# A change to a kernel

A Trainium2 kernel in Tile. Each change is traced through the code before it is run; then its result is given, and at the end why.

## The inputs

From the reference program:

~~~python
D_MODEL = 1024
BATCH = 1
SEQ = 1024
DEPTH = 1
CHUNK = 64
Q_BLOCK = 128
SB_HEADS = 8
SB_HEAD_DIM = 64
SB_WIDTH = SB_HEADS * SB_HEAD_DIM
HG_HEADS = 4
HG_HEAD_DIM = 128
HG_WIDTH = HG_HEADS * HG_HEAD_DIM
N_BRANCH = 2
D_FF = 4 * D_MODEL
IN_COLS = 3 * SB_WIDTH + 4 * HG_WIDTH + N_BRANCH * D_MODEL
EPS = 1e-6
kernel_name = "hybrid_stickbreak_hgrn2_gated_merge"
_drawn_inputs = setup_inputs
def setup_inputs(seed: int = 0) -> dict:
    key = jax.random.key(seed)
    ks = jax.random.split(key, 14)
    f32 = jnp.float32
    def nrm(k, shape, fan_in):
        return jax.random.normal(k, shape, f32) * (fan_in ** -0.5)
    return {
        "x": jax.random.normal(ks[0], (BATCH, SEQ, D_MODEL), f32),
        "norm1_g": 1.0 + 0.05 * jax.random.normal(ks[1], (DEPTH, D_MODEL), f32),
        "w_in": nrm(ks[2], (DEPTH, D_MODEL, IN_COLS), D_MODEL),
        "b_gate": 0.05 * jax.random.normal(ks[3], (DEPTH, N_BRANCH * D_MODEL), f32),
        "lb_logits": 0.5 * jax.random.normal(ks[4], (DEPTH + 1, HG_WIDTH), f32),
        "hg_norm_g": 1.0 + 0.05 * jax.random.normal(ks[5], (DEPTH, HG_WIDTH), f32),
        "w_o_sb": nrm(ks[6], (DEPTH, SB_WIDTH, D_MODEL), SB_WIDTH),
        "w_o_hg": nrm(ks[7], (DEPTH, HG_WIDTH, D_MODEL), HG_WIDTH),
        "w_out": nrm(ks[8], (DEPTH, D_MODEL, D_MODEL), D_MODEL),
        "norm2_g": 1.0 + 0.05 * jax.random.normal(ks[9], (DEPTH, D_MODEL), f32),
        "w_ff1": nrm(ks[10], (DEPTH, D_MODEL, D_FF), D_MODEL),
        "w_ff2": nrm(ks[11], (DEPTH, D_FF, D_MODEL), D_FF),
        "final_g": 1.0 + 0.05 * jax.random.normal(ks[12], (D_MODEL,), f32),
    }
def setup_inputs(seed=0):
    import zlib
    import numpy as np
    out = dict(_drawn_inputs(seed))
    spreads = {}
    factors = {'b_gate': 6.422, 'lb_logits': 2.921, 'hg_norm_g': 3.533}
    for name, (base, spread) in spreads.items():
        noise = np.random.default_rng([zlib.crc32(name.encode()), seed]).standard_normal(out[name].shape)
        drawn = base * np.exp(spread * noise) if base else spread * noise
        out[name] = __import__('jax').numpy.asarray(drawn.astype(out[name].dtype))
    for name, factor in factors.items():
        out[name] = (out[name] * factor).astype(out[name].dtype)
    return out
~~~

## The kernel

This version passes the check below. Parts that the changes do not touch are left out, as marked.

~~~python
from collections import deque
from contextlib import ExitStack
import concourse.bass as bass
import concourse.tile as tile
from concourse import mybir
from concourse._compat import with_exitstack
from concourse.masks import make_identity
F32 = mybir.dt.float32
F32R = mybir.dt.float32r
I32 = mybir.dt.int32
U8 = mybir.dt.uint8
AF = mybir.ActivationFunctionType
# ... lines 13 to 16 left out
P = 128
T = 1024
D = 1024
NT = T // P
KT = D // P
# ... lines 22 to 29 left out
C_Q, C_K, C_V = 0, 512, 1024
C_F, C_I, C_QH, C_GH = 1536, 2048, 2560, 3072
# ... lines 32 to 50 left out
):
# ... lines 52 to 54 left out
    W_IN, W_OSB, W_OHG, W_OUT = w_in[0], w_o_sb[0], w_o_hg[0], w_out[0]
# ... lines 56 to 60 left out
    spool = ctx.enter_context(tc.tile_pool(name="slots", bufs=N_FULL))
    hpool = ctx.enter_context(tc.tile_pool(name="halves", bufs=N_HALF))
    wpool = ctx.enter_context(tc.tile_pool(name="wts", bufs=2))
    psum = ctx.enter_context(tc.tile_pool(name="psum", bufs=8, space=PSUM))
    def slot(name, dt=F32):
        return spool.tile([P, 1024], dt, tag="s", name=name)
# ... lines 67 to 70 left out
    def bank(name):
        return psum.tile([P, 512], F32, tag="p", name=name)
    class Lane:
        def __init__(self):
            self.ends = []
            self.last = None
            self.gates = ()
# ... lines 78 to 83 left out
    def open_block(name):
# ... lines 85 to 89 left out
        else:
            ends = lanes["main"].ends
            lane.gates += tuple(ends[-AHEAD : len(ends) - AHEAD + 1])
# ... lines 93 to 103 left out
    def load(dst, src):
        last_load[0] = after(nc.sync.dma_start(dst, src), last_load[0])
# ... lines 106 to 123 left out
    def hi_lo(h, l, src, hi_behind=None):
        after(hi_copy(h, src), hi_behind)
        return lo_sub(l, src, h)
# ... lines 127 to 132 left out
    warm = bank("warm")
    for _ in range(10):
        matmul(warm[:, 0:P], ident, ident, start=True, stop=True)
    expo = cpool.tile([P, NT], F32, tag="expo", name="expo")
# ... lines 137 to 155 left out
        for src, n in vectors[i:j]:
            load(prow[i][r0 : r0 + n, :], src.rearrange("(a b) -> a b", b=P))
            r0 += n
    def turn_vectors(i, j):
        c0, n = (sum(n for _, n in v) for v in (vectors[:i], vectors[i:j]))
        pt = bank(f"ppar{i}")
# ... lines 162 to 209 left out
    class Acts:
        def __init__(self, name):
            self.name = name
            self.t = {}
# ... lines 214 to 219 left out
        def mov(self, kt, half):
            h, l = self.t[half, kt // 2]
            c = (kt % 2) * 512
            return h[:, c : c + 512], l[:, c : c + 512]
        def stat(self, kt, tb):
            h, l = self.t[tb // 4, kt // 2]
            c = (kt % 2) * 512 + (tb % 4) * P
            return h[:, c : c + P], l[:, c : c + P]
    def norm_transpose(acts, half, b0, n):
        for kt in range(KT):
            hi, lo = acts.t.get((half, kt // 2)) or acts.make(half, kt // 2)
            cs = slice(kt % 2 * 512 + b0 * P, kt % 2 * 512 + (b0 + n) * P)
            pb = bank(f"xnt{half}{kt}_{b0}")[:, 0 : n * P]
            open_block("main")
            for b in range(n):
                transpose(
                    pb[:, b * P : (b + 1) * P], xt[4 * half + b0 + b][:, kt * P : (kt + 1) * P]
                )
            g = prm[:, G1 + kt : G1 + kt + 1]
# ... lines 239 to 250 left out
    class Quads:
        def __init__(self):
            self.raw, self.hl, self.s1 = {}, {}, {}
            self.later = deque()
        @staticmethod
        def part(t, pr, n):
            return t.rearrange("p (k t) -> p k t", k=2)[:, :, pr * P : (pr + n) * P]
        def turned(self, q, pr, src, name):
            self.banks = {}
            for kp in (0, 2, 1, 3) if q else range(4):
                if pr == 0:
                    self.raw[q, kp] = slot(f"{name}q{q}{kp}")
                self.banks[kp] = pb = bank(f"{name}t{q}{pr}{kp}")
                open_block("fill")
                for j in range(2):
                    for i in range(2):
                        kt, b = 2 * kp + j, 2 * j + i
                        transpose(
                            pb[:, b * P : (b + 1) * P],
                            src[4 * q + 2 * pr + i][:, kt * P : (kt + 1) * P],
# ... lines 271 to 283 left out
        def first_hi(self, pr, kps=range(4)):
            for kp in kps:
                i = 1 + kp // 2
                if (i, kp % 2) not in self.hl:
                    self.hl[i, kp % 2] = tuple(slot(f"sq{n_}{i}{kp % 2}", F32R) for n_ in "hl")
                h, l, r = (
                    self.part(t, 2 * pr, 2) for t in (*self.hl[i, kp % 2], self.raw[0, kp])
# ... lines 291 to 296 left out
        def split_hi(self, i, kp):
            self.hl[i, kp] = h, l = tuple(slot(f"sq{n_}{i}{kp}", F32R) for n_ in "hl")
            hi_copy(h, self.summed(i)[kp])
        def split_lo(self, i, kp):
            h, l = self.hl[i, kp]
# ... lines 302 to 337 left out
        def split(self, i, kp):
            self.split_hi(i, kp)
            self.split_lo(i, kp)
        def sum_form(self, i):
            for kp in range(2):
                self.split(i, kp)
        def form(self, i, k):
            h, l = self.hl[i, k // 2]
            c = (k % 2) * 512
            return h[:, c : c + 512], l[:, c : c + 512]
    class Unit:
        late = False
        roomy = ()
        def split_t(self, hi_behind=None):
            pass
        def __init__(self, name, pieces, wide=False):
            self.name = name
            self.pieces = pieces
            self.wide = wide
            self.raw = None
            self.hl = None
        def load(self, upto=None):
            self.raw = self.raw or []
            for i, dmas in list(enumerate(self.pieces))[len(self.raw) : upto]:
                if i in self.roomy:
                    r = slot(f"{self.name}r{i}")
                else:
                    r = wpool.tile([P, 1024], F32, tag="raw", name=f"{self.name}r{i}")
                for lo_c, n, src in dmas:
                    kt = src.shape[1]
                    dst = r.rearrange("p (k c) -> p k c", k=kt)
                    load(dst[:, :, lo_c : lo_c + n], src)
                self.raw.append(r)
        def split(self, upto=None, hi_behind=None):
            self.load(upto)
            self.hl = self.hl or []
            for i, r in list(enumerate(self.raw))[len(self.hl) : upto]:
                if self.wide:
                    h = slot(f"{self.name}h{i}", F32R)
                    l = slot(f"{self.name}l{i}", F32R)
                else:
                    h = wpool.tile([P, 1024], F32R, tag="whi", name=f"{self.name}h{i}")
                    l = wpool.tile([P, 1024], F32R, tag="wlo", name=f"{self.name}l{i}")
                after(hi_lo(h, l, r, hi_behind), last_lo[0])
                self.hl.append((h, l))
    def cols_unit(name, parts):
        dmas, c = [], 0
        for mat, c0, n in parts:
            dmas.append((c, n, mat[:, c0 : c0 + n].rearrange("(k p) c -> p k c", p=P)))
            c += n
        return Unit(name, [dmas])
    class Stream:
        def __init__(self):
            self.jobs = []
            self.pos = 0
            self.gen = None
        def add(self, units, body):
            self.jobs.append((units, body))
            return len(self.jobs)
        def _start(self):
# ... lines 398 to 404 stand in the diff
            return any(u.late for us, _ in self.jobs[self.pos + 1 : self.pos + 2] for u in us)
        def prefetch(self, behind=None):
            nxt = []
            for us, _ in self.jobs[self.pos + 1 :]:
                nxt += [u for u in us if u.hl is None]
                if len(nxt) >= 2:
                    break
            if nxt:
                nxt[0].split(hi_behind=behind or lanes["fill"].last)
                nxt[0].split_t(behind)
            if len(nxt) > 1:
                nxt[1].load()
        def step(self):
            if self.gen is None:
                if self.pos >= len(self.jobs):
                    return False
                self._start()
            open_block("fill")
            if next(self.gen, StopIteration) is StopIteration:
                self.gen = None
                self.pos += 1
            return True
        def advance(self, n, upto):
            for _ in range(n):
                if self.pos >= upto or not self.step():
                    return
        def finish(self, upto):
            while self.pos < upto:
                if not self.step():
                    return
    st = Stream()
    def three(ps, wh, wl, xh, xl, first, last, goes_on=False):
        matmul(ps, wh, xh, start=first, stop=False, skip_group_check=goes_on)
        matmul(ps, wh, xl, start=False, stop=False, skip_group_check=goes_on)
        matmul(ps, wl, xh, start=False, stop=last, skip_group_check=goes_on)
    def proj_half(ps, hl, mov, nk, half, wcol=lambda k: k * P, ts=slice(0, 512)):
        wh, wl = hl
        for kt in range(nk):
            c = wcol(kt)
            xh, xl = (t[:, ts] for t in mov(kt, half))
            three(ps, wh[:, c : c + P], wl[:, c : c + P], xh, xl, kt == 0, kt == nk - 1)
            if kt % 2 == 1:
                yield
    def proj_jobs(group, acts):
        def body():
            for half in range(2):
                if half == 1 and st.late_next():
                    st.prefetch()
                for name, unit, ep in group:
                    ps = bank(f"{name}_{half}")
                    yield from proj_half(ps, unit.hl[0], acts.mov, KT, half)
                    ep(ps, half)
        return st.add([u for _, u, _ in group], body)
    def token_steps(name, unit, acts, tbs, epilogue):
        for tb in tbs:
            ps = bank(f"{name}_{tb}")[:, 0:256]
            for kt in range(KT):
                sh, sl = acts.stat(kt, tb)
                wh, wl = unit.hl[kt // 4]
                cs = slice((kt % 4) * 256, (kt % 4 + 1) * 256)
                three(ps, sh, sl, wh[:, cs], wl[:, cs], kt == 0, kt == KT - 1)
                if kt == 3:
# ... lines 467 to 472 stand in the diff
            [
                [
                    (
                        0,
                        256,
                        mat[k * 512 : (k + 1) * 512, c0 : c0 + 256].rearrange(
                            "(k p) c -> p k c", p=P
                        ),
                    )
                ]
                for k in range(2)
            ],
            wide=True,
        )
    xn = Acts("xn")
    def norm1(tbs):
        for tb in tbs:
            t = xt[tb]
            r = token_rstd(t, f"n1_{tb}", slot(f"n1scr{tb}"))
            in_turn(
                "dve",
                nc.vector.tensor_scalar(out=t, in0=t, scalar1=r, scalar2=None, op0=ALU.mult),
            )
    vt, qk, osb = {}, {}, {}
    def v_epilogue(quad):
        def ep(ps, tb):
            if tb % 2 == 0:
                vt[quad, tb // 2] = slot(f"V{quad}_{tb // 2}", F32R)
            V = vt[quad, tb // 2].rearrange("p (t h s d) -> p t h s d", t=2, h=4, s=2)
            src = ps.rearrange("p (h d) -> p h d", h=4)
            hi_lo(V[:, tb % 2, :, 0, :], V[:, tb % 2, :, 1, :], src)
        return ep
    def v_stat(h, tb):
        c = ((tb % 2) * 4 + h % 4) * P
        return vt[h // 4, tb // 2][:, c : c + P]
    def qk_epilogue(h):
        def ep(ps, half):
            if half == 0:
                qk[h] = tuple(slot(f"{n}{h}", F32R) for n in ("QH", "QL", "KS"))
            QH, QL, KS = qk[h]
            cs = slice(half * 512, (half + 1) * 512)
            hi_copy(KS[0:64, cs], ps[64:128])
            hi_copy(QH[0:64, cs], ps[0:64])
            lo_sub(KS[64:128, cs], ps[64:128], KS[0:64, cs])
            last_lo[0] = lo_sub(QL[0:64, cs], ps[0:64], QH[0:64, cs])
# ... lines 518 to 538 stand in the diff
                    ts = slice(b0 * P, (b0 + n) * P)
                    yield from proj_half(ps[:, ts], u_qk.hl[0], xn.mov, KT, half, ts=ts)
                    if b0 + n == 4:
                        ep(ps, half)
# ... lines 543 to 556 stand in the diff
    lastsel, turn_lo = [None], [None]
    def scores(h, qb):
        open_block("main")
# ... lines 560 to 567 stand in the diff
                matmul(
                    z[:, :n],
                    Q[:, qb * P : (qb + 1) * P],
                    KS[:, s0 : s0 + n],
                    start=i == 0,
                    stop=i == 1,
                )
            c0, e = int(s0 == 0), m - (s0 + m == nk)
            nc.scalar.activation(
                rm[:, s0 + c0 - 1 : s0 + m - 1], z[:, c0:m], AF.Sigmoid, scale=-0.125
            )
            nc.scalar.activation(bt[:, s0 : s0 + e], z[:, :e], AF.Sigmoid, scale=0.125)
        lastsel[0] = nc.gpsimd.memset(bt[:, nk - 1 : nk], 0.0)
        zs[h, qb] = (bt, rm)
    bits = cpool.tile([P, 1024], U8, tag="bits", name="bits")
    nc.gpsimd.memset(bits, 0)
    nc.vector.tensor_copy(bits[:, 1024 - P - 1 : 1023], ident)
    def weights(h, qb):
        nk = (qb + 1) * P
        bt, rm = zs[h, qb]
        cut = qb == NT - 1
        parts = ((512, nk - 1), (0, 512)) if cut else ((0, nk - 1),)
        for i, (a, b) in enumerate(parts):
            rr = rm[:, a:b][:, ::-1]
            sc = nc.vector.tensor_tensor_scan(
                out=rr,
                data0=rr,
                data1=bits[:, 1024 - nk + a : 1024 - nk + b][:, ::-1],
                initial=rm[:, b : b + 1] if i else 0.0,
                op0=ALU.mult,
                op1=ALU.max,
            )
            if i == 1:
                after(sc, turn_lo[0])
            mul(bt[:, a:b], bt[:, a:b], rm[:, a:b])
    def turn(h, qb, between):
        open_block("main")
        bt, rm = zs.pop((h, qb))
        qc, par = qb // 2, qb % 2
        nkb = 2 * qc + 2
        if (h, qc) not in wTt:
            wTt[h, qc] = [
                tuple(
                    slot_n(f"wT{n}{h}_{qc}_{k0}", 256 * min(nkb - k0, 4), F32R).rearrange(
                        "p (k q) -> p k q", q=256
                    )
                    for n in "hl"
                )
                for k0 in range(0, nkb, 4)
            ]
        tiles = wTt[h, qc]
# ... lines 619 to 622 left out
        order = list(enumerate(tiles))
        for i, (th, tl) in order[::-1] if qb == NT - 1 else order:
# ... lines 625 to 627 left out
            if qb == NT - 1 and i == 0:
                between()
                open_block("main")
            pw = bank(f"pw{h}_{qb}_{i}")
            for kb in range(n):
                s0 = (4 * i + kb) * P
                transpose(pw[:, kb * P : (kb + 1) * P], bt[:, s0 : s0 + P])
# ... lines 635 to 639 left out
    def values(h, qc):
        open_block("main")
        tiles = wTt.pop((h, qc))
        nkb = 2 * qc + 2
        po = bank(f"po{h}_{qc}")[:, 0:256]
# ... lines 645 to 693 left out
    def i_job(h):
        unit = wide_unit(f"wi{h}", W_IN, C_I + h * P)
# ... lines 696 to 700 left out
        return st.add([unit], lambda: token_steps(f"pji{h}", unit, xn, range(NT), ep))
# ... lines 702 to 708 left out
    def hg_jobs(h, between=None):
# ... lines 710 to 712 left out
        ):
            u = cols_unit(f"w{key}{h}", [(W_IN, c0 + h * P, P)])
            j_hg[h] = proj_jobs([(f"pj{key}{h}", u, ep)], xn)
# ... lines 716 to 753 left out
    def hg_levels(h):
        dec, k, q = (hg[h, n] for n in ("pp", "k", "q"))
        sc = hg[h, "sc"] = slot(f"sc{h}")
        def scores_of(name, H):
            open_block("main")
            S = bank(name)
            for c in range(NT):
# ... lines 761 to 769 left out
        def pairs_of(name, n, *products):
# ... lines 771 to 773 left out
            pair_lo[0] = after(hi_lo(h_, l_, t), longest_lo[0])
            return name, n, h_, l_
        def sums_of(pairs):
# ... lines 777 to 779 left out
            for c0 in range(0, n, 512):
                S = bank(f"{name}_{c0}")
# ... lines 782 to 787 left out
        def lay(mask, S, H):
            right = sc.rearrange("p (c n two h) -> p c n two h", c=NT, two=2, h=H)[:, :, :, 1]
            m = blocks_of(mask, H)[:, :, 1].unsqueeze(1).to_broadcast([P, NT, P // (2 * H), H])
            nc.vector.copy_predicated(
                right, m, S.rearrange("p (c n h) -> p c n h", c=NT, h=H)
            )
        pairs = pairs_of(f"sd{h}", T, (k, q, 0))
        for _, cs in halves():
            mul(q[:, cs], q[:, cs], dec[:, cs])
        yield LEVEL_SHARE[0]
        for l in range(7):
# ... lines 799 to 803 left out
            if l == 0:
                pairs = pairs_of(
                    f"sl{h}_{l}", 512, (blocks_of(k, 1)[:, :, 0, 0], blocks_of(q, 1)[:, :, 1, 0], 0)
                )
            elif l == 1:
                kv, qv = blocks_of(k, 2)[:, :, 0], blocks_of(q, 2)[:, :, 1]
                pairs = pairs_of(
                    f"sl{h}_{l}",
# ... lines 812 to 814 left out
            elif l < 5:
                S = scores_of(f"sl{h}_{l}", H)
            else:
                open_block("main")
                S = bank(f"sl{h}_{l}")
                for i, s0 in enumerate(c * P + b for c in range(NT) for b in blocks):
                    matmul(
                        S[0:H, i * H : (i + 1) * H],
                        k[:, s0 : s0 + H],
                        q[:, s0 + H : s0 + 2 * H],
# ... lines 825 to 845 left out
            else:
                for i, b in enumerate(blocks):
                    src = S[0:H].rearrange("p (c b t) -> p c b t", c=NT, t=H)[:, :, i, :]
                    nc.scalar.copy(chunks(sc)[b : b + H, :, b + H : b + 2 * H], src)
            yield LEVEL_SHARE[1 + l]
    def hg_tail(h):
        dec, k, q, v, sc = (hg.pop((h, n)) for n in ("pp", "k", "q", "v", "sc"))
        o = ohg[h] = slot(f"o{h}")
        fc = small.tile([P, NT], F32, tag="fc", name=f"fc{h}")
# ... lines 855 to 857 left out
        for half in range(2):
            n = 4 - half
            pk = bank(f"pk{h}_{half}")
# ... lines 861 to 864 left out
        yield TAIL_SHARE[0]
        open_block("main")
        for half in range(2):
            pkv = bank(f"pkv{h}_{half}")
# ... lines 869 to 887 left out
        yield TAIL_SHARE[1]
        ons = []
        for half in range(2):
            open_block("main")
            po = bank(f"pho{h}_{half}")
# ... lines 893 to 906 left out
            yield TAIL_SHARE[2 + half]
        for half, cs in halves():
            open_block("main")
            pot = bank(f"pot{h}_{half}")
# ... lines 911 to 916 left out
            yield TAIL_SHARE[4 + half]
    class Split:
        def __init__(self, name):
            self.name = name
            self.t = {}
        def put(self, i, src, half_=None):
            if i not in self.t:
                self.t[i] = tuple(slot(f"{self.name}{n}{i}", F32R) for n in "hl")
            cs = slice(0, 1024) if half_ is None else slice(half_ * 512, (half_ + 1) * 512)
            h, l = self.t[i]
            hi_lo(h[:, cs], l[:, cs], src[:, cs])
        def mov(self, kt, half):
            h, l = self.t[kt]
# ... lines 930 to 938 left out
    def half(name, dt=F32):
        return hpool.tile([P, 512], dt, tag="h", name=name)
    def add(out, a, b):
        return dve(nc.vector.tensor_tensor(out=out, in0=a, in1=b, op=ALU.add))
    def sub(out, a, b):
        return dve(nc.vector.tensor_tensor(out=out, in0=a, in1=b, op=ALU.subtract))
    pd = [dram(f"pd{cb}", [P, 2, 512]) for cb in range(KT)]
    gd = [dram(f"gd{cb}", [P, 512]) for cb in range(KT)]
    yd = [dram(f"yd{cb}", [P, 2, 512]) for cb in range(KT)]
# ... lines 948 to 954 left out
    def out_weight_sums():
        b11, b12, b21, b22 = (out_block(i, j) for i in range(2) for j in range(2))
        for i, src in ((1, b11), (3, b12), (2, b22), (4, b21)):
            after(nc.gpsimd.dma_start(tw[i], src), lastsel[0])
            yield
        for i, src in ((1, b12), (3, b22), (2, tw[1]), (4, tw[2])):
            after(nc.gpsimd.dma_start(tw[i], src, accum_op=ALU.add), lastsel[0])
            yield
    def gate_bias(which, cb):
        return prm[:, BG + which * KT + cb : BG + which * KT + cb + 1]
# ... lines 965 to 967 left out
    class RawUnit(Unit):
        late = True
        def __init__(self, name, cols):
            dmas = [[(0, P, W_IN[:, cs].rearrange("(k p) c -> p k c", p=P))] for cs in cols]
            super().__init__(name, dmas)
        def split(self, upto=None, hi_behind=None):
            if self.hl is not None:
                return
            self.load()
            ra, rb = self.raw
            h, l = (
                wpool.tile([P, 1024], F32R, tag=t, name=f"{self.name}{t}") for t in ("whi", "wlo")
            )
            hi_lo(h, l, ra, hi_behind)
            sub(rb, ra, rb)
            sub(rb[:, 512:], rb[:, 512:], rb[:, 0:512])
            self.hl = [(h, l)]
        def split_t(self, hi_behind=None):
            if len(self.hl) == 1:
                t = slot(f"{self.name}t", F32R)
                self.hl.append((t[:, 0:512], t[:, 512:]))
                hi_lo(*self.hl[1], self.raw[1][:, 512:], hi_behind)
    def raw_job(name, cols, pd, c11, begin=None, middle=None):
        u = RawUnit(name, cols)
        def steps_of(ps, wt, w0, half_, k0, start):
            wh, wl = u.hl[wt]
            for k in range(4):
                c = (w0 + k) * P
                xh, xl = xn.mov(k0 + k, half_)
                three(
                    ps, wh[:, c : c + P], wl[:, c : c + P], xh, xl, start and k == 0, k == 3, True
                )
                if k % 2 == 1:
                    yield
        def body():
            p1, p14 = (half(f"{n}_{name}") for n in ("p1", "p14"))
            ps, p4 = bank(f"pga{name}"), bank(f"pgq{name}")
            if begin:
                begin()
            yield from steps_of(ps, 0, 0, 0, 0, True)
            copied = nc.scalar.copy(p1, ps)
            nc.scalar.dma_start(pd[:, 0, :], p1)
            if len(u.hl) == 1:
                u.split_t()
            st.prefetch(copied)
            yield from steps_of(p4, 1, 0, 1, 4, True)
# ... lines 1014 to 1017 left out
            yield from steps_of(ps, 0, 4, 0, 4, False)
            c11(ps)
        return st.add([u], body)
    def gate_job(cb):
# ... lines 1022 to 1024 left out
        def middle():
            if cb == 3 or cb == KT - 1:
                whole_input(1, int(cb == KT - 1))
# ... lines 1028 to 1033 left out
        cols = [gate_cols(w, cb) for w in range(2)]
        return raw_job(f"wga{cb}", cols, pd[cb], c11, begin, middle)
# ... lines 1036 to 1050 left out
    def whole_input(i, j):
        for kp in range(2):
            h, l = (t.bitcast(F32) for t in xn.t[i, 2 * j + kp])
            nc.gpsimd.dma_start(l, h, accum_op=ALU.add)
            whole[i, j, kp] = l
    def sum_forms():
        raw = whole
        def split(m, kp, src):
            forms[m, kp] = tuple(slot(f"gs{n}{m}{kp}", F32R) for n in "hl")
            hi_lo(*forms[m, kp], src)
        for j in range(2):
            whole_input(0, j)
        yield from range(WAIT)
        s1, s2 = {}, {}
        for kp in range(2):
# ... lines 1066 to 1069 left out
            yield
            sub(s2[kp], s1[kp], raw[0, 0, kp])
            yield
            split(6, kp, s2[kp])
            yield
        for kp in range(2):
            split(5, kp, s1[kp])
            yield
        for kp in range(2):
            s3 = slot(f"gs3{kp}")
            sub(s3, raw[0, 0, kp], raw[1, 0, kp])
            yield
            split(7, kp, s3)
            yield
        summed[0].load()
        summed[0].load_sums()
        for kp in range(2):
            s4 = slot(f"gs4{kp}")
            sub(s4, raw[0, 1, kp], s2[kp])
            yield
            split(3, kp, s4)
            yield
        yield from range(3)
        summed[0].split()
    def sb_job(cp):
        src = W_OSB[:, cp * 256 : (cp + 1) * 256].rearrange("(k p) c -> p k c", p=P)
        unit = Unit(f"wo0{cp}", [[(0, 256, src)]])
        def body():
            if cp == 0:
                side.append(sum_forms())
            for j in range(2):
                cb = 2 * cp + j
                if 1 < cb + 1 < KT:
                    load_g1(cb + 1)
                g1 = g1r[cb]
                for i, cs in halves():
                    ps = bank(f"pys{cb}_{i}")
                    for _ in proj_half(
                        ps, unit.hl[0], a_sb.mov, 4, i, lambda k: k * 256 + j * P
                    ):
                        next(side[0], None)
                        yield
# ... lines 1112 to 1118 left out
        return st.add([unit], body)
# ... lines 1120 to 1126 left out
    j_raw += [gate_job(cb) for cb in range(len(j_raw), KT)]
    j_sb = [sb_job(cp) for cp in range(4)]
    class SumPair:
        roomy = ()
        def tile(self, tag, name, dt=F32):
            if tag in self.roomy:
                return slot(name, dt)
            return wpool.tile([P, 1024], dt, tag=tag, name=name)
        def __init__(self, name, cols):
            self.cb = name
            self.cols = cols
        def load(self):
            cb = self.cb
            self.raw = [self.tile("raw", f"wg{cb}r{i}") for i in range(2)]
            for i, s_, which in ((0, 0, 0), (0, 1, 1), (1, 1, 1)):
                load(
                    self.raw[i][:, s_ * 512 : (s_ + 1) * 512].rearrange("p (k c) -> p k c", k=4),
                    W_IN[i * 512 : (i + 1) * 512, self.cols[which]].rearrange(
                        "(k p) c -> p k c", p=P
                    ),
                )
        def sums(self):
            r0, r1 = self.raw
            s0, s1 = slice(0, 512), slice(512, 1024)
            sub(r0[:, s0], r0[:, s1], r0[:, s0])
            sub(r1[:, s0], r1[:, s1], r0[:, s0])
            sub(r0[:, s1], r1[:, s1], r0[:, s1])
        def casts_hi(self):
            cb = self.cb
            r0, r1 = self.raw
            s0, s1 = slice(0, 512), slice(512, 1024)
            h, l = (self.tile(t, f"{t}g{cb}", F32R) for t in ("whi", "wlo"))
            self.lows = [(l, r1, h)]
            self.w = {6: (h[:, s0], l[:, s0]), 3: (h[:, s1], l[:, s1])}
            h, l = (slot(f"tg{n}{cb}", F32R) for n in "hl")
            self.lows.append((l, r0, h))
            self.w.update({5: (h[:, s0], l[:, s0]), 7: (h[:, s1], l[:, s1])})
# ... lines 1164 to 1168 left out
        def split(self, behind=None):
            self.sums()
            self.casts_hi()
            self.casts_lo(len(self.lows), behind)
        def product(self, i, ps, start):
            open_block("fill")
            wh, wl = self.w[i]
            for k in range(4):
# ... lines 1177 to 1179 left out
                three(ps, wh[:, ws], wl[:, ws], xh, xl, start and k == 0, k == 3, True)
        def x6(self):
            self.X = bank(f"gX{self.cb}")
# ... lines 1183 to 1185 left out
        def y5(self):
            self.Y = bank(f"gY{self.cb}")
# ... lines 1188 to 1200 left out
    class HgPair(SumPair):
        def __init__(self, j):
            self.j = j
            super().__init__(f"h{j}", [g_cols(2 * j + i) for i in range(2)])
# ... lines 1205 to 1230 left out
    class GatePair(SumPair):
        def __init__(self, cb):
            super().__init__(cb, [gate_cols(w, cb) for w in range(2)])
        def load(self):
            cb = self.cb
            super().load()
            self.wo = half(f"wor{cb}")
            load(
                self.wo.rearrange("p (k c) -> p k c", k=4),
                W_OHG[:, cb * P : (cb + 1) * P].rearrange("(k p) c -> p k c", p=P),
            )
# ... lines 1242 to 1246 left out
        def casts_hi(self):
            super().casts_hi()
            h, l = self.hg = tuple(half(f"wo{n}{self.cb}", F32R) for n in "hl")
            hi_copy(h, self.wo)
            self.lows.append((l, self.wo, h))
        def hg_product(self, i):
            open_block("fill")
            ps = bank(f"pyh{self.cb}_{i}")
# ... lines 1255 to 1277 left out
        def out(self, i, y):
            kp, j = self.cb // 2, self.cb % 2
            if self.cb < 4:
                if i == 0:
                    if j == 0:
                        mgs.make(0, kp)
                    hi_lo(*(t[:, j * 512 : (j + 1) * 512] for t in mgs.t[0, kp]), y)
# ... lines 1285 to 1306 left out
    gp = [GatePair(cb) for cb in range(KT)]
    summed = [HgPair(0), HgPair(1)] + [gp[4 * i + j] for j in range(4) for i in range(2)]
    def gates():
        h0, h1, v0, v1, v2, v3 = summed[:6]
        turns.update(on=True, act=None, dve=None)
        h1.roomy, v0.roomy = ("whi", "wlo"), ("raw",)
# ... lines 1313 to 1373 left out
        for v, n, m in zip(summed[3:], summed[4:] + [None], summed[5:] + [None] * 2):
# ... lines 1375 to 1379 left out
            elif n:
                n.split(v.u2_sum)
# ... lines 1382 to 1385 left out
            else:
                out_form["11"].split()
# ... lines 1388 to 1401 left out
    def norm2_sums(tb, parts=1):
# ... lines 1403 to 1419 left out
    def norm2_scale(tb, parts=1):
# ... lines 1421 to 1436 left out
    def leave_h(tb, behind=None):
        hd[tb] = dram(f"hd{tb}", [P, D])
        after(nc.gpsimd.dma_start(hd[tb], hres[tb]), behind)
    def out_unit(name, src):
        pieces = [src[i * 256 : (i + 1) * 256, :].rearrange("(k p) c -> p k c", p=P) for i in range(2)]
        return Unit(f"wout{name}", [[(0, 512, t)] for t in pieces], wide=True)
# ... lines 1443 to 1445 left out
        src = tw[int(n)] if len(n) == 1 else out_block(int(n[0]) - 1, int(n[1]) - 1)
        out_form[n] = out_unit(n, src)
        out_form[n].load()
    def out_operands(w=(), m=(), last=None):
        for n in w:
            if n not in out_form:
                out_load(n)
            out_form[n].split()
# ... lines 1454 to 1456 left out
    def merged_load(n, last=None):
        merged[n], merged_raw[n] = [], []
        for kp in range(2):
            r = slot(f"m{n}r{kp}")
            merged_raw[n].append(r)
            merged[n].append(tuple(slot(f"m{n}{x}{kp}", F32R) for x in "hl"))
# ... lines 1463 to 1466 left out
    def merged_split(n, last=None, kps=range(2)):
        for kp in kps:
            r, (h, l) = merged_raw[n][kp], merged[n][kp]
            if kp == 0 or last is None:
                hi_lo(h, l, r)
            else:
                hi_lo(h[:, 0:512], l[:, 0:512], r[:, 0:512])
                hi_lo(h[:, 512:1024], l[:, 512:1024], last)
    def out_product(ps, a, w, tb, start):
        open_block("fill")
        for k in range(4):
            c = k % 2 * 512
            sh, sl = (t[:, c + tb * P : c + (tb + 1) * P] for t in merged[a][k // 2])
            wh, wl = (t[:, c : c + 512] for t in out_form[w].hl[k // 2])
            three(ps, sh, sl, wh, wl, start and k == 0, k == 3, True)
    def rows(tb):
        return slice((tb + 4) % NT * P, ((tb + 4) % NT + 1) * P)
    left, right = slice(0, 512), slice(512, 1024)
    oX, oY, oV = {}, {}, {}
    def out_start():
        merged["11"] = [mgs.t[0, kp] for kp in range(2)]
        for tb in range(NT):
            hres.append(slot(f"h{tb}"))
        for tb in range(4):
            load(hres[4 + tb], X[rows(4 + tb), :])
        out_operands(["3"], ["3"])
        for tb in range(4):
            W = bank(f"pwW{tb}")
# ... lines 1495 to 1502 left out
        for tb in range(4):
            oX[tb] = bank(f"pwX{tb}")
# ... lines 1505 to 1512 left out
        for tb in range(4):
# ... lines 1514 to 1522 left out
        for tb in range(4):
# ... lines 1524 to 1530 left out
            if tb > 1:
                pairs[tb - 2].split()
    def out_y(tb):
        oY[tb] = bank(f"pwY{tb}")
# ... lines 1535 to 1537 left out
    def out_v(tb):
        oV[tb] = bank(f"pwV{tb}")
# ... lines 1540 to 1547 left out
    NPAIR, NCH = FF // 256, FF // 512
# ... lines 1549 to 1556 left out
    class UpPair:
        w = None
        def __init__(self, j):
            self.j = j
            self.t = {}
        def load(self):
            self.raw = []
            for i in range(2):
                if self.j < 3:
                    r = slot(f"w1_{self.j}r{i}")
                else:
                    r = wpool.tile([P, 1024], F32, tag="raw", name=f"w1_{self.j}r{i}")
                r = r.rearrange("p (k c) -> p k c", k=4)
                src = W_F1[i * 512 : (i + 1) * 512, self.j * 256 : (self.j + 1) * 256]
                load(r, src.rearrange("(k p) c -> p k c", p=P))
                self.raw.append(r)
        def split_first(self):
# ... lines 1574 to 1578 left out
            else:
                c_h, c_l = (
                    half(f"b11{n}{j}", F32R).rearrange("p (k c) -> p k c", k=4) for n in "hl"
                )
            hi_lo(c_h, c_l, r0[:, :, 0:P])
            self.w = {1: (c_h, c_l)}
        def split_hi(self):
# ... lines 1586 to 1588 left out
            self.d = d_h, d_l = tuple(
# ... lines 1590 to 1600 left out
        def split(self):
            self.split_hi()
            self.split_lo()
# ... lines 1604 to 1609 left out
        def sum_hi(self, i):
            h, l = (
                slot(f"t{i}{n}{self.j}", F32R).rearrange("p (k c) -> p k c", k=4) for n in "hl"
# ... lines 1613 to 1623 left out
        def product(self, i, ps, start, stop=False):
            open_block("fill")
            wh, wl = self.w[i]
            for k in range(4):
                xh, xl = hn.form(i, k)
                three(ps, wh[:, k], wl[:, k], xh, xl, start and k == 0, k == 3, True)
# ... lines 1630 to 1632 left out
        def w1(self):
            self.W = bank(f"pW{self.j}")
# ... lines 1635 to 1647 left out
        def x6(self):
            self.X = bank(f"pX{self.j}")
# ... lines 1650 to 1652 left out
        def y5(self):
            self.Y = bank(f"pY{self.j}")
# ... lines 1655 to 1701 left out
    def prepare(j):
        if j < NPAIR:
            u = pairs[j]
            u.load()
            u.split()
# ... lines 1707 to 1709 left out
    def mlp_up():
# ... lines 1711 to 1716 left out
        u.split()
# ... lines 1718 to 1734 left out
        v.split()
# ... lines 1736 to 1768 left out
    GROUPS = (
# ... lines 1770 to 1794 left out
    def finish_tokens(tb, earlier=None):
        r = inv_root(nc.vector if tb >= 4 else nc.gpsimd, fin[tb, 1], fin[tb, 0], f"fr{tb}")
        y = slot(f"y{tb}")
        for n, cs in halves():
# ... lines 1799 to 1808 left out
            q = nc.gpsimd if tb < 4 else nc.scalar if tb == NT - 1 and n == 0 else nc.sync
# ... lines 1810 to 1812 left out
    steps = [(gi, c) for gi in range(len(GROUPS)) for c in range(NCH)]
    NST = len(steps)
    din, ops, pmb = {}, {}, {}
    def down_load(i):
        if i >= NST:
            return
        gi, c = steps[i]
        s_, raw = {}, {}
        for m, b0, b1, _ in GROUPS[gi]:
# ... lines 1822 to 1825 left out
                    t = wpool.tile([P, 1024], F32, tag="raw", name=f"w2_{i}{q}")
# ... lines 1827 to 1837 left out
    def down_split(i):
        if i >= NST:
            return
        gi, c = steps[i]
        s_, raw = din.pop(i)
        ops[i] = []
        for n_, (m, b0, b1, sign) in enumerate(GROUPS[gi]):
# ... lines 1845 to 1854 left out
            else:
                th, tl = (two_rows(slot(f"t{n}{tag}", F32R)) for n in "hl")
            hi_lo(th, tl, src)
            sh, sl = (two_rows(slot(f"s{n}{tag}", F32R)) for n in "hl")
            hi_lo(sh, sl, s_[m])
            ops[i].append((m, sh, sl, th, tl))
    def down_products(c, tb, m, sh, sl, th, tl):
        open_block("fill")
        if c == 0:
            pmb[m, tb] = bank(f"pm{m}_{tb}")
        ts_ = slice(tb * P, (tb + 1) * P)
        for k in range(2):
            three(
                pmb[m, tb], sh[:, k, ts_], sl[:, k, ts_], th[:, k], tl[:, k],
                c == 0 and k == 0, c == NCH - 1 and k == 1,
            )
    def land(m, tb):
        for q, sign in LANDS[m]:
            h = hres[4 * (int(q[0]) - 1) + tb]
            cs = slice((int(q[1]) - 1) * 512, int(q[1]) * 512)
            ins = (add if sign > 0 else sub)(h[:, cs], h[:, cs], pmb[m, tb])
        return ins
    def mlp_down():
        for i, (gi, c) in enumerate(steps):
            last = gi == len(GROUPS) - 1
            down_load(i + 2)
            down_split(i + 1)
            if last and 0 < c < 5:
                finish_tokens(c - 1)
            if last and c == NCH - 2:
                continue
            if not last or c < NCH - 2:
                for o in ops[i]:
                    for tb in range(4):
                        down_products(c, tb, *o)
                        if c == NCH - 1:
                            land(o[0], tb)
            else:
                for tb in range(4):
                    for b in (1, 0):
                        down_products(c - b, tb, *ops[i - b][0])
                    landed = land(6, tb)
                    half_ssq(4 + tb, 1)
                    if tb:
                        finish_tokens(3 + tb, landed)
                finish_tokens(NT - 1)
            if i < NT - 1:
                for tb in (0, 1) if i == 0 else (i + 1,):
                    hres[tb] = slot(f"hb{tb}")
                    load(hres[tb], hd[tb])
            if gi == 1 and c == 0:
                gfb[0] = slot("gf")
                load(gfb[0], final_g.partition_broadcast(P))
            if last and c < 4:
                half_ssq(c, 0)
                half_ssq(c, 1)
                half_ssq(4 + c, 0)
                mul(hres[4 + c][:, 0:512], hres[4 + c][:, 0:512], gfb[0][:, 0:512])
    for tb in (0, 1):
# ... lines 1914 to 1925 stand in the diff
    turn_vectors(0, 1)
    norm1((1,))
# ... lines 1928 to 1934 stand in the diff
    st.advance(5, 1)
# ... lines 1936 to 1948 stand in the diff
    n_first = 3
    ready = deque()
    wsums = out_weight_sums()
    done = 0
    for i, it in enumerate(items):
        if i + 1 < len(items):
            weights(*items[i + 1])
        if i + 2 < len(items):
            st.finish(j_qk[items[min(i + 4, len(items) - 1)][0]])
            scores(*items[i + 2])
        if i % 6 == 5:
            next(wsums, None)
        want = n_first + (i + 1) * (n_fill - n_first) // len(items)
        st.advance(want - done, j_fill)
        done = want
        before = ready.popleft() if ready else None
        def between():
            if before:
                values(*before)
        r = turn(*it, between)
        togo = len(items) - i
        if togo < 3:
            for ins in forget[:2] if togo == 2 else forget[2:]:
                after(ins, (turn_hi if togo == 2 else turn_lo)[0])
            if togo == 2:
                longest_lo.append(turn_lo[0])
        if it[1] != NT - 1:
            between()
        if r:
            ready.append(r)
    while ready:
        values(*ready.popleft())
    make_masks()
    st.finish(j_hg[0])
    STEPS = (28, 42, 40, 38, 19)
    owed = 0.0
    for h in range(NHG + 1):
        lev = hg_levels(h) if h < NHG else iter(())
        tail = hg_tail(h - 1) if h > 0 else iter(())
        upto = (j_hg[2], j_hg[3], j_raw[5], j_sb[2], j_sb[3])[h]
        rate = STEPS[h] / (sum(LEVEL_SHARE) * (h < NHG) + sum(TAIL_SHARE) * (h > 0))
        going = True
        while going:
            going = False
            for g in (lev, tail):
                share = next(g, None)
                if share is not None:
                    going = True
                    owed += share * rate
                    st.advance(int(owed), upto)
                    owed -= int(owed)
        if h + 1 < NHG:
            st.finish(j_hg[h + 1])
    st.finish(j_sb[3])
# ... lines 2003 to 2008 left out
    turns.update(on=True, act=None, dve=None)
    for tb in range(4):
# ... lines 2011 to 2021 left out
    for tb in range(4):
# ... lines 2023 to 2026 left out
    out_form["22"].split(1)
    hn.leave(0, 0)
    out_form["22"].split()
# ... lines 2030 to 2089 left out
    hn.split(5, 0)
# ... lines 2091 to 2111 left out
    hn.split(3, 0)
    relu(first[0].a22, first[0].a22)
    hn.split(3, 1)
# ... lines 2115 to 2124 left out
def kernel(**inputs):
# ... lines 2126 to 2128 left out
    from concourse import mybir as _mybir
    from concourse.bass_utils import run_bass_kernel_spmd as _run
# ... lines 2131 to 2140 left out
    for i, (shape, dtype) in enumerate(_OUTS):
# ... lines 2142 to 2146 left out
    got = tuple(r.results[0][f"out_{i}_dram"] for i in range(len(_OUTS)))
    return got[0]
~~~

## The check

Each version is built for the chip and then run in the instruction-level simulator with its race detector on. The run must end, and the outputs must be finite and agree with the reference within bounds. A version can fail by a data race, a semaphore race, a deadlock, NaN or inf, wrong values, a read of memory that it has not written, or a refusal by the build. The simulator fills memory that was never written with NaN and refuses most reads of bytes that still belong to an earlier tile. Tile gives a tile its slot at its first write; tiles of one tag take their slots in the order in which the code first writes them, while other ready work may be reordered; a deadlock over slots is found when the kernel is built.

## Change 1, to the kernel above

~~~diff
--- before.py
+++ after.py
@@ -398,7 +398,7 @@
             units, body = self.jobs[self.pos]
             for u in units:
                 u.split()
-            if self.pos > 0 and not units[-1].late and not self.late_next():
+            if self.pos > 0 and not (units and units[-1].late) and not self.late_next():
                 self.prefetch()
             self.gen = body()
         def late_next(self):
@@ -467,6 +467,37 @@
                     yield
             epilogue(ps, tb)
             yield
+    class Values:
+        def __init__(self):
+            self.raw, self.hl = {}, {}
+        @staticmethod
+        def cols(t, q):
+            return t.rearrange("p (k c) -> p k c", k=2)[:, :, q * 256 : (q + 1) * 256]
+        def load(self, q, pieces):
+            for i in pieces:
+                if q == 0:
+                    self.raw[i] = slot(f"wvr{i}")
+                src = W_IN[i * 256 : (i + 1) * 256, C_V + q * 256 : C_V + (q + 1) * 256]
+                load(self.cols(self.raw[i], q), src.rearrange("(k p) c -> p k c", p=P))
+        def split(self, q, pieces=range(4)):
+            for i in pieces:
+                if q == 0:
+                    self.hl[i] = tuple(slot(f"wv{n}{i}", F32R) for n in "hl")
+                hi_lo(*(self.cols(t, q) for t in (*self.hl[i], self.raw[i])))
+        def steps(self, tbs, quads, epilogues):
+            n = 256 * len(quads)
+            for tb in tbs:
+                ps = bank(f"pjv{quads[0]}_{tb}")[:, 0:n]
+                for kt in range(KT):
+                    sh, sl = xn.stat(kt, tb)
+                    c = kt % 2 * 512 + quads[0] * 256
+                    wh, wl = (t[:, c : c + n] for t in self.hl[kt // 2])
+                    three(ps, sh, sl, wh, wl, kt == 0, kt == KT - 1)
+                    if kt % (8 // len(quads) // 2) == 8 // len(quads) // 2 - 1 and kt < KT - 1:
+                        yield
+                for i, q in enumerate(quads):
+                    epilogues[q](ps[:, i * 256 : (i + 1) * 256], tb)
+                yield
     def wide_unit(name, mat, c0):
         return Unit(
             name,
@@ -518,21 +549,14 @@
             for Q in (QH, QL):
                 nc.gpsimd.dma_start(Q[64:128, cs].bitcast(F32), Q[0:64, cs].bitcast(F32))
         return ep
-    def v_unit(quad):
-        return wide_unit(f"wv{quad}", W_IN, C_V + quad * 256)
-    def v_job(quad):
-        unit = v_unit(quad)
-        return st.add(
-            [unit], lambda: token_steps(f"pjv{quad}", unit, xn, range(NT), v_epilogue(quad))
-        )
     def qk_item(h):
         u = cols_unit(f"wqk{h}", [(W_IN, C_Q + h * DHS, DHS), (W_IN, C_K + h * DHS, DHS)])
         return f"pjqk{h}", u, qk_epilogue(h)
+    values_in = Values()
+    v_eps = [v_epilogue(q) for q in range(2)]
     def first_job():
         name, u_qk, ep = qk_item(0)
-        u_v = v_unit(0)
         def body():
-            v_ep = v_epilogue(0)
             for half, parts in enumerate((((0, 2), (2, 2)), ((0, 4),))):
                 ps = bank(f"{name}_{half}")
                 for b0, n in parts:
@@ -543,14 +567,13 @@
                     if half == 0 and b0 > 0:
                         st.prefetch()
                     tb = 4 * half + b0
-                    yield from token_steps("pjv0", u_v, xn, range(tb, tb + n), v_ep)
-        return st.add([u_qk], body), u_qk, u_v
-    j_first, u_qk0, u_v0 = first_job()
+                    yield from values_in.steps(range(tb, tb + n), (0, 1)[: 1 + half], v_eps)
+            yield from values_in.steps(range(4), (1,), v_eps)
+        return st.add([u_qk], body), u_qk
+    j_first, u_qk0 = first_job()
     j_qk = {0: j_first}
     for h in range(1, NHS):
         j_qk[h] = proj_jobs([qk_item(h)], xn)
-        if h == 4:
-            v_job(1)
     QB_ORDER = (7, 0, 6, 1, 5, 2, 4, 3)
     items = [(h, qb) for h in range(NHS) for qb in QB_ORDER]
     zs, wTt, seen = {}, {}, {}
@@ -560,8 +583,9 @@
         nk = (qb + 1) * P
         QH, QL, KS = qk[h]
         bt, rm = slot_n(f"bt{h}_{qb}", nk), slot_n(f"rm{h}_{qb}", nk)
-        for s0 in range(0, nk, 512):
-            m = min(nk - s0, 512)
+        piece = nk // 2 if nk == 640 else min(nk, 512)
+        for s0 in range(0, nk, piece):
+            m = min(nk - s0, piece)
             n = max(m, 256)
             z = bank(f"z{h}_{qb}_{s0}")
             for i, Q in enumerate((QH, QL)):
@@ -1914,12 +1938,12 @@
         load_x(tb)
     load_vectors(0, 1)
     u_qk0.load()
-    u_v0.roomy = (1,)
-    u_v0.load(1)
+    values_in.load(0, range(2))
     load_x(2)
-    u_v0.load()
+    values_in.load(0, range(2, 4))
     for tb in range(3, NT):
         load_x(tb)
+    values_in.load(1, range(4))
     load_vectors(1, 6)
     turns["on"] = True
     norm1((0,))
@@ -1928,7 +1952,7 @@
     u_qk0.split()
     norm_transpose(xn, 0, 0, 2)
     st.advance(4, 1)
-    u_v0.split()
+    values_in.split(0)
     norm1((2, 3))
     st.advance(3, 1)
     norm_transpose(xn, 0, 2, 2)
@@ -1936,13 +1960,14 @@
     norm1(range(4, NT))
     st.advance(4, 1)
     norm_transpose(xn, 1, 0, 4)
+    values_in.split(1)
     turns["on"] = False
     turn_vectors(1, 6)
     lower_bounds()
     st.advance(11, j_qk[0])
     scores(*items[0])
     weights(*items[0])
-    st.advance(1, j_qk[0])
+    st.advance(3, j_qk[0])
     scores(*items[1])
     st.finish(j_qk[0])
     n_fill = 126
~~~

### Trace

1. The hunks, in order.
 - `_start`: the test gains `units and`.
 - New class `Values`: four raw slots `wvr{i}`, eight slots `wv{h,l}{i}` (tag "s"), banks `pjv{q}_{tb}` up to 512 wide.
 - `v_unit` and `v_job` go. `first_job` drops `u_v` and calls `values_in.steps` for both quads.
 - The loop over `h` drops `v_job(1)`.
 - `scores`: 640 keys are cut 320+320 instead of 512+128.
 - Start-up: `values_in.load` and `split` replace `u_v0`; `advance(1)` becomes `advance(3)`.

2. `_start`. For a job with units, `not (units and units[-1].late)` equals the old test. An empty list would now skip the index. No behaviour moves for the jobs printed.

3. Layout of the value weights. `load` takes rows `i * 256 : (i + 1) * 256`, two k blocks, into `t.rearrange("p (k c) -> p k c", k=2)[:, :, q*256:(q+1)*256]`. So in piece i, element k*512 + q*256 + c holds row block 2i+k, value column q*256+c. `steps` reads `hl[kt // 2]` at `kt % 2 * 512 + quads[0] * 256`, width n. For kt=5, quads (0,1): piece 2, offset 512, width 512: both quads of block 5. For kt=7, quads (1,): piece 3, 768 to 1024. In range and matching. The views step partitions only in dim 0, and the DMA's last dim is contiguous.

4. PSUM shape. With two quads the output is 512 fp32, 2048 bytes. The Trainium skill's PSUM page caps a matmul's output at one 2 KiB bank, 512 fp32, so it fits. One group covers the whole region: start at kt=0, stop at kt=7. No second group opens in that bank, so no clearing of `has_written` bits can lose a partial sum. The epilogues receive `ps[:, 0:256]` and `ps[:, 256:512]`, each a width that `(h d)` with h=4 accepts, giving d=64.

5. Is any weight or activation read before it is written? Count generator steps. `proj_half` yields four times per part. A single-quad token block takes two steps (kt=3 and the end). A two-quad block has 8//2//2=2, so it yields at kt 1, 3, 5 and the end: four steps.
 - `advance(4, 1)`: steps 1–4, the projection of blocks 0–1, after `norm_transpose(xn, 0, 0, 2)`.
 - `values_in.split(0)` then writes quad 0 of all eight tiles.
 - `advance(3, 1)`: steps 5–7, tb 0 complete and the first half of tb 1. It reads only quad 0 columns.
 - After `norm_transpose(xn, 0, 2, 2)`, the `st.advance(5, 1)` between the hunks: step 8 ends tb 1, steps 9–12 project blocks 2–3.
 - `advance(4, 1)`: step 13 runs `ep(ps, 0)` and `prefetch` and begins tb 2; step 16 ends tb 3.
 - `norm_transpose(xn, 1, 0, 4)` and `values_in.split(1)`.
 - `advance(11, j_qk[0])`: steps 17–20 project half 1; step 21 runs `ep(ps, 1)` and starts tb 4 with quads (0,1); steps 22–24 finish it; 25–27 cover most of tb 5.
 The first read of quad 1 is step 21, behind `split(1)`, which is behind `load(1, range(4))`. Every read has its writer earlier in program order.

6. Half 1 of those comes from step 21, before the call. `advance(3)` adds steps 28–30, then `scores(*items[1])`, then `finish`. Order holds.

7. V tiles. `v_epilogue` makes a slot when `tb % 2 == 0`. Quad 1 sees tb 4,5,6,7 then 0,1,2,3: each even tb precedes its odd one, so `vt[1, 2]`, `[1, 3]`, `[1, 0]`, `[1, 1]` each exist before the second write. All four are complete at `finish(j_qk[0])`, before any `values(h, qc)` with h of 4 or more. Removing `v_job(1)` leaves no reader without a writer.

8. Partial rewriting of shared tiles. `load(1)` writes quad 1 columns of raw tiles while `split(0)` reads quad 0 columns; `split(1)` writes quad 1 columns of `hl` while matmuls read quad 0. The bytes are disjoint, and Tile orders whatever it regards as overlapping by program order. In that order every predecessor can finish: the loads wait for no later compute. The turn ordering of `split(1)` also sits behind `norm_transpose`, which needs the x loads issued earlier on the same chain. No cycle appears.

9. Slots of tag "s": can the start need more than exist? `N_FULL` is left out, so count. If each x tile takes a slot, the third `norm_transpose` peak is: x 4 remaining, raw 4, hl 8, xn 16, qk 3, V 2 = 37. At the end of the first job: xn 16, hl 8, V 8, qk 3, bt/rm of qb 7 2 = 37, plus the small pair of qb 0. Raw slots go after `split(1)`.
 For comparison, the old version in mid attention, late in `v_job(1)`: xn 16, its wide weights 4, V up to 8, qk of two heads 6, bt/rm 4, wT of qc 3 4, which is 42 at the most, outputs excluded. Not every term need coincide, so this is support, not proof. Later the new one lacks the 4 wide weights. The early loop has 4 more V slots than before, with xn 16, V 8, qk 6, bt/rm 4, wT 4 = 38, below that figure. The exact limit remains unseen.

10. Fill pace. `n_fill = 126` is unchanged though about 17 steps of `v_job(1)` leave the stream, so HGRN jobs start somewhat earlier. `advance` stops at `j_fill`, and `st.finish(j_qk[...])` still forces each head's Q/K before its scores. The effect is earlier allocation of head 0's HGRN tiles; their bodies are left out. It adds a little slot pressure and no wrong operand.

11. `scores` at 640. Piece 320: s0=0 gives c0=1, e=320, writing `rm[0:319]` from `z[1:320]` and `bt[0:320]`. s0=320 gives c0=0, e=319, writing `rm[319:639]` from `z[0:320]` and `bt[320:639]`. The memset supplies `bt[639]`. `weights` reads `rm[0:639]`: all written. For nk=128, piece 128, n=256 stays; for 384 one piece; for 896, 512 then 384. Each z is at most 512 wide, its own bank. The matmul reads KS 320 to 640, inside the tile.

12. Legality. The new splits are the same copy and subtract pair on SBUF operands, three dims at most. The PSUM epilogue has one PSUM input per instruction as before. `wpool` "raw" now serves fewer tiles at the start, so its two buffers are under less demand.

13. Forecast: the riskiest new access is the 512-wide read of quad 1 weights at step 21, closed by `values_in.split(1)` standing before `st.advance(11, j_qk[0])`. The residual doubt is a slot deadlock at the build, since `N_FULL` is not printed; the old mid-loop demand makes it unlikely. A pass is expected.

Verdict before the run: it passes the check (chance of passing: 80 in 100).

### Result

The version deadlocked.

~~~text
DeadlockException: Deadlock detected!
Tile wTh3_3_0_2077 (needed by I-2105, InstTensorCopy from kernel.py::118) is waiting for a slot of tag 's' of pool 'slots' (bufs=40); all of that tag's slots are held by KS3_1401, KS4_1623, KS5_1822, KS6_2057, QH3_1399, QH4_1621, QH5_1820, QH6_2055, QL3_1400, QL4_1622, QL5_1821, QL6_2056, V0_0_340, V0_1_506, V0_2_675, V0_3_760, V1_0_820, V1_1_875, V1_2_678, V1_3_763, osb0_1104, osb1_1858, wTh3_3_4_2079, wTl3_3_4_2080, xnh00_212, xnh01_224, xnh02_236, xnh03_248, xnh10_536, xnh11_552, xnh12_568, xnh13_584, xnl00_213, xnl01_225, xnl02_237, xnl03_249, xnl10_537, xnl11_553, xnl12_569, xnl13_585.
Tile wi0r1_2385 (needed by I-2386, InstDMACopy from kernel.py::105) is waiting for a slot of tag 'raw' of pool 'wts' (bufs=2); all of that tag's slots are held by wi0r0_2383, wq0r0_2187.
If the tiles on a line above must be live at the same time, raise bufs= for their tag or give some of them another tag.
  line 2169, in kernel: with _tile.TileContext(nc) as tc:
~~~

## Trying a fix

Tag 's' has 40 slots: 16 hold xn, 8 V, 2 osb, 2 wT and 12 the KS, QH and QL of heads 3 to 6. `wTh3_3_0` comes first in `turn(3, 7)`, item 24. Step 9 counted two heads; step 10 kept `n_fill = 126` although the removed `v_job(1)` took 17 steps after head 4's. A Q/K job takes 9 steps, its tiles coming at the fifth: head 6's at 45 + 5 = 50. At item 24 `want` is 3 + 25 * 123 // 64 = 51, so they precede the turn; before, step 50 was in `v_job(1)`. The wT tiles need 42 slots, and head 3 has scores left. The 'raw' line is likely the stall's consequence. A repair must withhold those 17 steps where they stood, after step 36; merely lowering `n_fill` would still bring four heads together.

~~~diff
--- before.py
+++ after.py
@@ -1985,4 +1985,5 @@
             next(wsums, None)
         want = n_first + (i + 1) * (n_fill - n_first) // len(items)
+        want = max(min(want, 36), want - 17)
         st.advance(want - done, j_fill)
         done = want
~~~

The count now rests at 36 while the old stream ran `v_job(1)`, then continues 17 lower. Heads 5, 6 and 7 get their tiles near items 28, 33 and 37, as before the change, so at `turn(3, 7)` the demand is 16 + 8 + 2 + 6 + 4 = 36. Later HGRN jobs return to their old places, without the four wide weights. `st.finish` still forces needed heads. Left-out pools and a later hidden fault remain the risk; a pass is expected. Chance of passing: 84 in 100.

The patched version passed the check.

The run confirms the held pace for this check; the patched version was not run on a chip. The patch cures the fault and keeps all of change 1, but `st.advance` adds no fill step at items 18 to 25. "merely lowering `n_fill` would still bring four heads together" is false in general: at a low enough value `st.finish`, forcing head h at item 8h − 4, sets the pace. Withholding the 17 steps after step 36 is therefore one repair, and "A repair must withhold" is too strict.

## Why change 1 failed

The deciding rule, from the message, is that tag "s" has 40 slots: a tile whose first write comes next in code order needs one that is free, or that work not waiting on it can release. Before the change no printed line of the loop limited directly how many heads had live tiles; `want` limited only the fill steps. The 17 steps of `v_job(1)`, two for each of eight token blocks plus its end, held back head 5 and later heads only because they stood in the stream.

On a chip. The build stops while the instructions are being ordered, so no program exists and nothing reaches a chip.

The trace in hindsight. Step 10 held the cause and dropped it: "HGRN jobs start somewhat earlier … It adds a little slot pressure". It assumed that the freed steps move only HGRN work. They first move heads 5 to 7 forward, because `j_qk[h] = proj_jobs(...)` stands before those jobs. `st.finish(j_qk[...])` sets only the least progress; `st.advance(want - done, j_fill)` puts no head limit on it. The patched version gives `want` that limit for the length of the removed job.

Step 9's sum for the new loop counted the Q/K tiles of two heads, where the message lists four. It left out osb, two slots, and charged four to bt/rm, while the message lists no bt or rm tile at the stall. Its figure of 42 for the passing version exceeds the 40 slots, so it could not serve as a ceiling, and step 13 rested on it.

To carry over. When a change removes, shortens or moves a job in a paced fill stream, recompute the pacing constant's step positions and count which later jobs' tiles become live at each main-loop item; a `finish` call bounds the stream only from below.
